# A change to a kernel

A Trainium2 kernel in raw Bass. Each change is traced through the code before it is run; then its result is given, and at the end why.

## The inputs

From the reference program:

~~~python
D_MODEL = 1024
BATCH = 1
SEQ = 512
DEPTH = 2
GRID_W = 64
CTX_LEN = 256
N_EVEN = (DEPTH + 1) // 2
N_ODD = DEPTH // 2
HEAD_DIM = 64
ATTN_HEADS = (D_MODEL // 2) // HEAD_DIM
ATTN_KV_HEADS = ATTN_HEADS // 4
ATTN_GROUP = ATTN_HEADS // ATTN_KV_HEADS
WINDOW = 128
ATTN_BLOCK = 128
ROPE_BASE = 10000.0
HGRN_EXPAND = 128
HGRN_WIDTH = D_MODEL // 2
HGRN_HEADS = HGRN_WIDTH // HGRN_EXPAND
HGRN_DK = HGRN_EXPAND
HGRN_DV = HGRN_EXPAND
CHUNK = 64
RET_HEADS = 4
RET_DK = D_MODEL // RET_HEADS
RET_DV = 2 * RET_DK
RET_BASE = 10000.0
FFN_HIDDEN = -(-8 * D_MODEL // (3 * 256)) * 256
A_Q = ATTN_HEADS * HEAD_DIM
A_KV = ATTN_KV_HEADS * HEAD_DIM
EVEN_PARTS = (('a_q', A_Q), ('a_k', A_KV), ('a_v', A_KV), ('b_q', HGRN_WIDTH), ('b_ff', HGRN_WIDTH),
              ('b_fb', HGRN_WIDTH), ('b_i', HGRN_WIDTH), ('b_g', HGRN_WIDTH))
EVEN_IN = A_Q + 2 * A_KV + 5 * HGRN_WIDTH
EVEN_OUT = A_Q + HGRN_HEADS * HGRN_DV
ODD_OUT = RET_HEADS * RET_DV
EPS = 1e-6
def setup_inputs(seed=0):
    out = dict(first_inputs(seed))
    for name, value in second_inputs(seed + 1).items():
        if name != "x":
            out[name + "_2"] = value
    return out
def setup_inputs(seed=0):
    import zlib
    import numpy as np
    out = dict(_drawn_inputs(seed))
    spreads = {}
    factors = {'norm_g': 3.002,
     'attn_qk_norm_g': 8.0,
     'attn_sink': 8.0,
     'hgrn_out_norm_g': 8.0,
     'hgrn_lb': 8.0,
     'conv_dw_b_2': 11.458,
     'conv_ln_b_2': 20.404,
     'diff_lambda_k2_2': 11.322,
     'post_mix_w_2': 4.056,
     'pre_mlp_w_2': 3.759,
     'post_mlp_w_2': 4.194,
     'conv_ln_w_2': 7.074,
     'diff_lambda_k1_2': 3.797,
     'diff_subln_w_2': 5.852,
     'delta_norm_w_2': 8.0}
    for name, (base, spread) in spreads.items():
        noise = np.random.default_rng([zlib.crc32(name.encode()), seed]).standard_normal(out[name].shape)
        drawn = base * np.exp(spread * noise) if base else spread * noise
        out[name] = jnp.asarray(drawn.astype(out[name].dtype))
    for name, factor in factors.items():
        out[name] = (out[name] * factor).astype(out[name].dtype)
    return out
~~~

## The kernel

This version passes the check below. Parts that the changes do not touch are left out, as marked.

~~~python
from contextlib import ExitStack
import math
import numpy as np
import concourse.bass as bass
from concourse import mybir
ALU = mybir.AluOpType
ACT = mybir.ActivationFunctionType
AXX = mybir.AxisListType.X
F32 = mybir.dt.float32
F32R = mybir.dt.float32r
F16, BF16 = mybir.dt.float16, mybir.dt.bfloat16
U32 = mybir.dt.uint32
# ... lines 13 to 69 left out
DIFF_DIM, DIFF_STACK = 32, 96
# ... lines 71 to 127 left out
    def wait(self, n=None):
# ... lines 129 to 137 left out
class Core:
    def __init__(self, nc, table, at):
# ... lines 140 to 143 left out
        self.parts = [(0, H0, at_word("stream", 0, H0)), (H0, C0, at_word("work", H0, C0)),
# ... lines 145 to 150 left out
        self.ps = nc.alloc_psum_tensor("banks", [P, 8, 512], F32)
# ... lines 152 to 184 left out
    def hold(self, bank, n):
        for _ in range(n):
            self.nc.tensor.matmul(self.ps[0:1, bank, 0:P], self.sb(ONES0, 1), self.ident(), start=True, stop=True)
# ... lines 188 to 199 left out
class Dense:
    def __init__(self, core, w, rhs, k_tiles, groups, col, segs, finish, split=False, widths=None):
        self.core, self.rhs, self.groups, self.col, self.segs, self.finish = core, rhs, groups, col, segs, finish
# ... lines 203 to 213 left out
    def load(self, sp, i, u):
        core, C = self.core, len(self.chunks)
        j, c = divmod(u, C)
# ... lines 217 to 250 left out
    def run(self, name, after=None, before=None, side=None):
        core, nc, C, B, G, K = self.core, self.core.nc, len(self.chunks), self.body, self.groups, self.K
# ... lines 253 to 282 left out
        def banks(j, f, third=False):
# ... lines 284 to 290 left out
        def wait_unit(eng, i, u):
            j, c = divmod(u, C)
# ... lines 293 to 312 left out
        def splitter(eng, weights, tiles, halves_done, tiles_done, first, second, next_halves, extra=None):
            def run(evacuate):
# ... lines 315 to 353 left out
                for u in range(n, units):
                    i, v = divmod(u, B * C)
# ... lines 356 to 370 left out
        with nc.Block() as block:
# ... lines 372 to 390 left out
            def _(pe):
# ... lines 392 to 480 left out
                def two_groups():
                    lag = before.LAG
                    for k in range(K + lag):
# ... lines 484 to 486 left out
                        if k == K + lag - 1:
                            before.squares_complete(pe)
                        if k >= lag:
                            group_tile(1, k - lag)
# ... lines 491 to 509 left out
                elif self.idle:
                    if len(self.segs) > 1:
                        pe.wait_ge(free[(G - 2) % 2], (G // 2 + 1) * 2 * releases)
                    core.hold(4 + (G - 2) % 2 * 2, self.idle)
# ... lines 514 to 519 left out
            def wait_tile(eng, i, n):
# ... lines 521 to 523 left out
                j, k = divmod(m, K) if m >= 0 else (-1, m + K)
# ... lines 525 to 721 left out
def opening_stage(core, nc, a, x_in, ctx_in, home, following):
# ... lines 723 to 755 left out
    with nc.Block() as block:
# ... lines 757 to 769 left out
        def _(pe):
# ... lines 771 to 796 left out
            for b in range(12):
                if b >= 4:
                    pe.wait_ge(turned_used, b - 4 + 2)
                for q in range(4):
                    k, t = divmod(b * 4 + q, 6)
# ... lines 802 to 875 left out
class Modulation:
# ... lines 877 to 879 left out
        self.core, self.nc, self.mod_w, self.first, self.groups = core, nc, mod_w, first, groups
        self.slots, self.sums, self.halves_at = slots, sums, halves_at
        self.before, self.opens = None, False
# ... lines 883 to 896 left out
    def load(self, sp, at):
        S = len(self.slots)
        if at == 0 and self.before is not None:
            sp.wait_ge(self.before.spread, 1)
        for m in self.halves(at):
            if m >= S:
                sp.wait_ge(self.step, self.OPS * (m - S + 1))
            layer, g = divmod(self.first + m // 2, 12)
# ... lines 905 to 907 left out
    def vector(self, dve, at):
        core, nc = self.core, self.nc
        for m in self.halves(at):
            q, h = divmod(m, 2)
# ... lines 912 to 931 left out
        nc, core = self.nc, self.core
# ... lines 933 to 953 left out
        core, nc = self.core, self.nc
# ... lines 955 to 964 left out
    N, ROWS = 5, 10
    def __init__(self, core, nc, mod):
        self.core, self.nc, self.mod = core, nc, mod
# ... lines 968 to 990 left out
        core = self.core
# ... lines 992 to 1020 left out
        core, nc = self.core, self.nc
# ... lines 1022 to 1053 left out
        core, nc = self.core, self.nc
# ... lines 1055 to 1060 left out
        core, nc = self.core, self.nc
# ... lines 1062 to 1081 left out
        core, nc = self.core, self.nc
# ... lines 1083 to 1096 left out
        core, nc = self.core, self.nc
# ... lines 1098 to 1115 left out
        self.core, self.wide, self.quarters = core, wide, 6 if wide else 4
# ... lines 1117 to 1142 left out
class ShiftNorm:
# ... lines 1144 to 1146 left out
    def __init__(self, core, nc, segs, gain, shift, scale, home, own=False):
        self.core, self.nc, self.segs, self.gain, self.shift, self.scale = core, nc, segs, gain, shift, scale
# ... lines 1149 to 1160 left out
    def ready(self, pe, k):
        if k in self.POOL:
            pe.wait_ge(self.pool_low, self.POOL.index(k) + 1)
# ... lines 1164 to 1176 left out
        nc, core = self.nc, self.core
# ... lines 1178 to 1189 left out
    def tensor(self, pe):
# ... lines 1191 to 1193 left out
        self.core.hold(7, 3)
# ... lines 1195 to 1198 left out
        self.core.hold(7, 13)
    def scalar(self, act):
        core, nc = self.core, self.nc
# ... lines 1202 to 1215 left out
        core = self.core
# ... lines 1217 to 1223 left out
        core, nc = self.core, self.nc
# ... lines 1225 to 1244 left out
class PlainNorm:
    SEMS = 16
    POOL = (1, 3, 5)
    LAG = 2
    def __init__(self, core, nc, gain, home, post=None):
        self.core, self.nc, self.gain, self.home, self.post = core, nc, gain, home, post
# ... lines 1251 to 1266 left out
    def new_x(self, eng, k):
        if k in self.POOL:
            eng.wait_ge(self.pool_moved, self.POOL.index(k) + 1)
# ... lines 1270 to 1275 left out
    def tensor(self, pe):
        if self.post:
            self.home.row_sums(self.nc, 5, self.home.total).then_inc(self.y_summed, 1)
            self.core.hold(7, 3)
            pe.wait_ge(self.y_rstd, 1)
            self.home.spread(self.nc, 0, self.places(4)).then_inc(self.y_spread, 1)
            self.core.hold(7, 16)
        else:
            self.home.row_sums(self.nc, 7, self.home.total).then_inc(self.summed, 1)
            self.core.hold(5, 4)
# ... lines 1286 to 1298 left out
        core, nc = self.core, self.nc
# ... lines 1300 to 1319 left out
        core = self.core
# ... lines 1321 to 1337 left out
        core, nc = self.core, self.nc
# ... lines 1339 to 1367 left out
def final_stage(core, nc, home, w, y, out):
    (summed, std_done, rstd_done, spread, scaled, moved, turned, copied, stored) = core.sems(9)
    tok = core.sb(U0, 4 * D).rearrange("p (t d) -> p t d", t=4)
    with nc.Block() as block:
        @block.tensor
        def _(pe):
            home.row_sums(nc, 5, home.total).then_inc(summed, 1)
            core.hold(7, 3)
            pe.wait_ge(rstd_done, 1)
            home.spread(nc, 0, [core.ps[:, 4, q * P:(q + 1) * P] for q in range(4)]).then_inc(spread, 1)
            core.hold(7, 20)
# ... lines 1379 to 1389 left out
        def _(act):
# ... lines 1391 to 1393 left out
            for n in range(8):
                half, t = divmod(n, 4)
# ... lines 1396 to 1415 left out
def group_norm(core, nc, name, groups, ones, count, segs, eps, then=None, scratch=T0):
# ... lines 1417 to 1485 left out
def head_norm(core, nc, name, items, pairs, count, segs, eps, then=None, scratch=T0):
    lo, w = min(s[0] for s in segs), sum(s[1] for s in segs)
    N, R, ns, Q = len(items), 2 if pairs else 1, len(segs), w // P
# ... lines 1489 to 1508 left out
    with nc.Block() as block:
# ... lines 1510 to 1531 left out
        def _(pe):
# ... lines 1533 to 1539 left out
            core.hold(7, 14)
# ... lines 1541 to 1586 left out
def window_stage(core, nc, tiles, kdup, vtok, ident16, mask16):
    steps = [(p, i) for p in range(4) for i in range(6)]
    N = len(steps)
# ... lines 1590 to 1592 left out
    (ctx_scored, scored, maxed, exped, normalised_even, normalised_odd, turned, turned_copied, weighted, out_done,
# ... lines 1594 to 1623 left out
    with nc.Block() as block:
        @block.tensor
        def _(pe):
            def scores(s):
                p, i = steps[s]
                ks, m0 = keys(i)
                n = len(ks)
                q = [tiles[p][f * HD:(f + 1) * HD, i * P:(i + 1) * P] for f in range(2)]
                k = [kdup[p // 2][f * HD:(f + 1) * HD] for f in range(2)]
                bank = lambda b, a, w: core.ps[:, (s % 2) * 3 + b, a:a + w]
                if s >= 2:
                    pe.wait_ge(exped, 2 * (s - 1))
                if n == 0:
                    nc.tensor.matmul(bank(1, 0, CTX), q[0], k[0][:, 0:CTX], start=True, stop=True)
                    nc.tensor.matmul(bank(2, 0, CTX), q[1], k[1][:, 0:CTX], start=True, stop=True).then_inc(scored, 1)
                    return
                lat = [bank(0, 512 - n * P, n * P), bank(2, 0, n * P)]
                near = slice(CTX + ks[0] * P, CTX + (ks[0] + n) * P)
                for f in range(2):
                    nc.tensor.matmul(lat[f], ident16, mask16[:, m0:m0 + n * P], start=True, stop=False)
                nc.tensor.matmul(bank(1, 0, CTX), q[0], k[0][:, 0:CTX], start=True, stop=True).then_inc(ctx_scored, 1)
                nc.tensor.matmul(lat[1], q[1], k[1][:, near], start=False, stop=True)
                nc.tensor.matmul(lat[0], q[0], k[0][:, near], start=False, stop=True)
                pe.wait_ge(ctx_scored, p * 4 + i - 1)
                nc.tensor.matmul(bank(1, CTX, CTX), q[1], k[1][:, 0:CTX], start=True, stop=True).then_inc(scored, 1)
            def turn(g):
# ... lines 1650 to 1653 left out
                if g >= 2:
                    pe.wait_ge(turned_copied, g - 1)
                if g - 2 in hosted:
                    pe.wait_ge(out_done, hosted[g - 2] + 1)
# ... lines 1658 to 1661 left out
            def weigh(s):
                p, _ = steps[s]
                n, kv = blocks(s), p // 2
                pe.wait_ge(turned_copied, first_chunk[s] + len(chunk_widths[n]))
                if out_chunk(s) - 2 in hosted:
                    pe.wait_ge(out_done, hosted[out_chunk(s) - 2] + 1)
# ... lines 1668 to 1674 left out
            scores(0)
            scores(1)
            for s in range(N):
                if s + 2 < N:
                    scores(s + 2)
                g = first_chunk[s]
                turn(g)
                if s:
                    weigh(s - 1)
# ... lines 1684 to 1686 left out
            weigh(N - 1)
        @block.scalar
        def _(act):
            def exps(s):
                L = blocks(s) * P
                act.wait_ge(maxed, s + 1)
                if s >= 2:
                    act.wait_ge(turned, first_chunk[s - 1])
                nc.scalar.activation(small(s, 3), small(s, 2), ACT.Exp)
                for f in range(2):
                    nc.scalar.activation(pr[s % 2][:, f * L:(f + 1) * L], span(s)[:, f, :], ACT.Exp,
                                         bias=small(s, 1)[:, f:f + 1], scale=HD ** -0.5,
                                         accum_out=small(s, 4)[:, f:f + 1]).then_inc(exped, 1)
            def copy(g):
# ... lines 1701 to 1704 left out
                nc.scalar.activation(pt[s % 2][:, b * P:(b + w) * P], core.ps[:, turn_bank(g), 0:w * P],
                                     ACT.Copy).then_inc(turned_copied, 1)
            exps(0)
            for s in range(N):
                if s + 1 < N:
                    exps(s + 1)
# ... lines 1711 to 1713 left out
        def _(dve):
            chain = Chain(dve, chain_s)
            def top(s):
                p, _ = steps[s]
                dve.wait_ge(scored, s + 1)
                if s >= 2:
                    dve.wait_ge(normalised_odd, s - 1)
                chain(nc.vector.reduce_max(small(s, 0), span(s), AXX))
                chain.wait()
                chain(nc.vector.scalar_tensor_tensor(out=small(s, 1), in0=small(s, 0), scalar=-HD ** -0.5,
                                                     in1=core.sb(SINK0 + 8 + 2 * p, 2), op0=ALU.mult, op1=ALU.min))
                chain.wait()
                nc.vector.tensor_tensor(small(s, 2), core.sb(SINK0 + 2 * p, 2), small(s, 1), ALU.add).then_inc(maxed, 1)
# ... lines 1727 to 1736 left out
            def out(s):
                p, i = steps[s]
                dve.wait_ge(weighted, s + 1)
                if s < N - 1:
                    dve.wait_ge(turned_copied, out_chunk(s) + 1)
                nc.vector.tensor_copy(tiles[p][:, i * P:(i + 1) * P], out_at(s)).then_inc(out_done, 1)
            top(0)
            for s in range(N):
                if s + 1 < N:
                    top(s + 1)
# ... lines 1747 to 1751 left out
def gla_stage(core, nc, name):
    NCH = T // CH
    orders = [list(range(NCH)), list(range(CTX // CH - 1, -1, -1)) + list(range(NCH - 1, CTX // CH - 1, -1))]
# ... lines 1755 to 1760 left out
    S = core.sb(o, NCH * P); o += NCH * P
# ... lines 1762 to 1780 left out
    with nc.Block() as block:
# ... lines 1782 to 1787 left out
        def _(act):
# ... lines 1789 to 1794 left out
            def exps(r):
                h, d = runs[r]
                act.wait_ge(cum_done, r + 1)
                if r >= 3:
                    act.wait_ge(outs_done, 2 * (r - 2))
                nc.scalar.activation(DEC[r % 3], ch3(CU)[:, :, at_end[d]], ACT.Exp)
                nc.scalar.activation(QS[r % 3], CU, ACT.Exp).then_inc(e_done, 1)
                if r >= 2:
                    act.wait_ge(prod_done, 3 * (r - 1))
                    act.wait_ge(kd_done, r - 1)
                nc.scalar.activation(KK[r % 2], core.u(10 + 4 * d + h), ACT.Identity, bias=core.col(LBV0 + 4 + h),
                                     scale=core.col(NLBV0 + h)).then_inc(kk_done, 1)
                act.wait_ge(k_done, 2 * r + 1)
                if r >= 2:
                    act.wait_ge(scored, r - 1)
                nc.scalar.activation(KE[r % 2], QE[r % 2], ACT.Exp, scale=-1.0).then_inc(e_done, 1)
                act.wait_ge(e_done, 4 * r + 2)
                nc.scalar.activation(QE[r % 2], QE[r % 2], ACT.Exp).then_inc(e_done, 1)
                act.wait_ge(k_done, 2 * r + 2)
                nc.scalar.activation(KDC[r % 2], KDC[r % 2], ACT.Exp).then_inc(e_done, 1)
# ... lines 1815 to 1825 left out
            exps(0)
            exps(1)
            for r in range(R):
# ... lines 1829 to 1831 left out
                if r + 2 < R:
                    exps(r + 2)
# ... lines 1834 to 1934 left out
        def _(pe):
            def scores(r):
                h, d = runs[r]
                pe.wait_ge(prod_done, 3 * r + 3)
                for c in range(NCH):
                    for e in range(2):
                        s0 = c * CH + e * CH // 2
                        a, w = ((CH // 2, CH // 2) if (d, e) == (0, 1) else (0, CH // 2) if (d, e) == (1, 0) else (0, CH))
                        t0 = c * CH + a
                        p0 = (c % 2) * CH + e * CH // 2
                        o0 = (c // 2) * CH + a
                        mm = nc.tensor.matmul(core.ps[p0:p0 + CH // 2, 2, o0:o0 + w], KE[r % 2][:, s0:s0 + CH // 2],
                                              QE[r % 2][:, t0:t0 + w], start=True, stop=True)
                mm.then_inc(scored, 1)
# ... lines 1949 to 1963 left out
            core.hold(7, 22)
            scores(0)
            turn(0)
            for r, (h, d) in enumerate(runs):
# ... lines 1968 to 1986 left out
                if r + 1 < R:
                    scores(r + 1)
# ... lines 1989 to 1997 left out
    both = [(0, CTX), (CTX, SEQ)]
# ... lines 1999 to 2002 left out
class OddHeads(Dense):
# ... lines 2004 to 2013 left out
        core, s = self.core, u % SLOTS
        cols = self.col(0, u)
        sp.dma_start(core.slot(s)[:, 0:KD, 0:GW], self.w[:, 0:KD, cols:cols + GW]).then_inc(core.ring_ready[s], 16)
    def run_heads(self, out0, following, before):
        core, nc, N = self.core, self.core.nc, self.UNITS
# ... lines 2019 to 2029 left out
        bank = lambda u, f, seg: core.ps[:, 4 * seg + (u % 2) * 2 + f, 0:(SEQ, CTX)[seg]]
# ... lines 2031 to 2051 left out
        with nc.Block() as block:
# ... lines 2053 to 2070 left out
            def _(pe):
# ... lines 2072 to 2106 left out
                def scores(h, j):
                    if j >= 2:
                        pe.wait_ge(weighted, 6 * h + j - 1)
                    elif h and j == 1:
                        pe.wait_ge(std_done, h)
                    jc = slice(j * P, (j + 1) * P)
                    for n in range(2):
                        kh, qh = k_high(h, n)[:, jc], q_high(h, n)
                        nc.tensor.matmul(s_bank(j), k_low[n][:, jc], qh, start=(n == 0), stop=False)
                        nc.tensor.matmul(s_bank(j), kh, q_low[n], start=False, stop=False)
                        mm = nc.tensor.matmul(s_bank(j), kh, qh, start=False, stop=(n == 1))
                    mm.then_inc(scored, 1)
# ... lines 2119 to 2131 left out
                def retention(h):
                    pe.wait_ge(qk_low, 4 * h + 4)
                    for j in range(8):
                        if j < 6:
                            scores(h, j)
# ... lines 2137 to 2231 left out
            def _(dve):
# ... lines 2233 to 2262 left out
                def weigh(h, j):
# ... lines 2264 to 2294 left out
                for h in range(ODD_H):
# ... lines 2296 to 2313 left out
                    weigh(h, 0)
                    for j in range(1, 6):
# ... lines 2316 to 2318 left out
                        weigh(h, j)
# ... lines 2320 to 2355 left out
class Convolutions:
# ... lines 2357 to 2364 left out
        self.core, self.nc, self.l, self.a, self.pl = core, nc, l, a, pl
# ... lines 2366 to 2383 left out
    def evacuated(self, eng, t):
        at = IN2_ORDER.index(t // 2)
# ... lines 2386 to 2402 left out
        core, nc, l = self.core, self.nc, self.l
# ... lines 2404 to 2470 left out
        core, nc, pl = self.core, self.nc, self.pl
# ... lines 2472 to 2499 left out
        core, nc, l = self.core, self.nc, self.l
# ... lines 2501 to 2559 left out
        core, nc = self.core, self.nc
# ... lines 2561 to 2607 left out
class DeltaPlan:
    def __init__(self, core):
# ... lines 2610 to 2628 left out
        for _ in range(2):
            self.run.append({n: take(w) for n, w in (("d", 512), ("vn", 256), ("s", 256))})
            self.run[-1].update({n: [take(512) for _ in range(3)] for n in ("at", "qg")})
            self.run[-1].update({n: [take(256), take(256)] for n in ("rv", "kd")})
# ... lines 2633 to 2640 left out
        self.both = [u2(core, 2), u2(core, 3)]
# ... lines 2642 to 2644 left out
def mixer_stage(core, nc, a, l, pl):
    LV, H, DD = 7, 6, DIFF_DIM
    lam0 = 0.8 - 0.6 * math.exp(-0.3 * l)
    (prep_in, row_read, diff_done, low_done, high_done, e_ready, qg_done, at_exp, e_exp, betas_in, e_scaled, at_masked,
# ... lines 2649 to 2651 left out
     subtracted, turned, turned_copied, weighted, out_done, chain_s, loads_in, kv_copied) = core.sems(51)
# ... lines 2653 to 2668 left out
    level_of = lambda h, lv: h * LV + lv
    masked_of = lambda h, lv: h * (LV - 1) + lv
    moved_at = lambda h, lv: h * (2 * LV - 1) + 2 * lv + 1
    done_at = lambda h, lv: h * (2 * LV - 1) + min(2 * lv + 2, 2 * LV - 1)
    turned_at = lambda h, lv: h * (2 * LV - 2) + 2 * lv - 1
    saved_at = lambda h, lv: h * (2 * LV - 2) + 2 * lv
    unit_at = lambda h: 2 * h + 1 if h else 2
    full_at = lambda h: min(2 * h + 4, 2 * H + 1)
    c64 = lambda ap: ap.rearrange("p (c n) -> p c n", n=HD)
    def width(lv):
        return 32 if lv in (2, 3, 4) else HD
    def tile(ap, lv, c, e):
        w = width(lv)
        first = c * HD + e * w % HD
        return ap[e * w:(e + 1) * w, first:first + w]
    def unit(lv, e):
        w = width(lv)
        return core.ident()[e * w:(e + 1) * w, e * w:(e + 1) * w]
    def mixed(h, lv):
        return pl.mixed[h % 2] if lv in (0, 1, 3, 5) else pl.spare
    def mixed_next(h, lv):
        return mixed(h, lv + 1) if lv else mixed(h, 0)
    def moved(ap, lv):
        if lv == 5:
            return c64(ap)[:, :, 32:64]
        b = 1 << lv
        return ap.rearrange("p (n r) -> p n r", r=4 * b)[:, :, b:3 * b]
    def stayed(ap, lv):
        if lv == 5:
            return c64(ap)[:, :, 0:32]
        b = 1 << lv
        return bass.AP(tensor=ap.tensor, offset=ap.offset, ap=[ap.ap[0], [4 * b, 256 // (4 * b)], [3 * b, 2], [1, b]])
    def u_of(h, d, c):
        return pl.u[h % 2][:, d * 512 + c * P:d * 512 + (c + 1) * P]
    def half(h):
        return slice((h % 2) * HD, (h % 2 + 1) * HD)
    def order(d):
        return range(4) if d == 0 else range(3, -1, -1)
    steps = [(h, i) for h in range(6) for i in range(4)]
    N = len(steps)
    slots = LV * (H + 1)
    split_at = {1: 1, 11: 2}
# ... lines 2711 to 2719 stand in the diff
        @block.sync
        def _(sp):
            sp.dma_start(pl.pairs, core.const("pairs")).then_inc(loads_in, 16)
            sp.dma_start(pl.dist, core.const("dist")).then_inc(loads_in, 16)
            for n, name in enumerate(("diff_lambda_q1_2", "diff_lambda_k1_2", "diff_lambda_q2_2", "diff_lambda_k2_2")):
                sp.dma_start(pl.lamv[:, n * 32:(n + 1) * 32], a[name][l].partition_broadcast(P)).then_inc(loads_in, 16)
            for h in range(H):
                t = h // 2
                sp.wait_ge(pair_low, 2 * t + 2)
                if h >= 2:
                    sp.wait_ge(scored, 8 * (h - 1))
                parts = [(pl.high[n].bitcast(F32), tiles_of(n, t)) for n in range(2)]
                for m in range(2):
                    mp = (2 * h + m) % 4
                    for n, (high, low) in enumerate(parts):
                        for place, src in enumerate(((low, high, high), (high, low, high))[n]):
                            sp.dma_start(pl.stack[h % 2][m][n][place * DD:(place + 1) * DD].bitcast(F32),
                                         src[mp * DD:(mp + 1) * DD]).then_inc(stack_in[h % 2], 16)
        @block.tensor
        def _(pe):
            def prepare(h, step):
                hh = half(h)
                q, k = u2(core, 13 + h // 2), u2(core, 16 + h // 2)
                if step == 0:
                    if h:
                        pe.wait_ge(at_done, 2 * h)
                elif step < 3:
                    pe.wait_ge(diff_done, 2 * h + step)
                else:
                    pe.wait_ge(s_ready, h + 1)
                for c in range(4):
                    if step < 2:
                        g = cols(pl.gsum, h, step)[:, c:c + 1].broadcast_to([P, P])
                        mm = nc.tensor.transpose(prep_bank[:, cc(c)], g, core.ident())
                    else:
                        mm = nc.tensor.matmul(prep_bank[:, cc(c)], k[hh, cc(c)], (k if step == 2 else q)[hh, cc(c)],
                                              start=True, stop=True)
                mm.then_inc(prep_in, 1)
            def pairs(h, lv):
                if lv < LV - 1:
                    pe.wait_ge(level_masked, masked_of(h, lv) + 1)
                if lv == 0:
# ... lines 2762 to 2816 left out
                mm.then_inc(vn_sum, 1)
            def results(h, n):
                hh = half(h)
                if n == 0:
                    pe.wait_ge(at_done, 2 * h + 2)
                    if h >= 2:
                        pe.wait_ge(o_copied, h - 1)
                pe.wait_ge(vn_copied, 8 * h + 2 * n + 2)
                if n < 3:
                    for d in range(2):
                        R, c = pl.run[d], order(d)[n]
                        mm = nc.tensor.matmul(ds_bank(d, hh), R["kd"][h % 2][:, ch(c)], R["vn"][:, ch(n)], start=True,
                                              stop=True)
                    mm.then_inc(ds_done, 1)
                for d in range(2):
                    R, c = pl.run[d], order(d)[n]
                    nc.tensor.matmul(out_bank[hh, cc(c)], R["vn"][:, ch(n)], R["at"][h % 3][:, cc(c)],
                                     start=(n == 0 and d == 0), stop=False, skip_group_check=True)
            def results_of_states(h):
                hh = half(h)
                pe.wait_ge(qg_done, 2 * h + 2)
                for n in range(1, 4):
                    for d in range(2):
                        R, c = pl.run[d], order(d)[n]
                        mm = nc.tensor.matmul(out_bank[hh, cc(c)], R["s"][hh, (n - 1) * HD:n * HD],
                                              R["qg"][h % 3][hh, cc(c)], start=False, stop=(n == 3 and d == 1),
                                              skip_group_check=True)
                mm.then_inc(o_done, 1)
            def before(h, lv):
                if h:
                    if lv in (0, 2, 5):
                        values(h - 1, (0, 2, 5).index(lv) if lv < 5 else 3)
                    if lv in (1, 4):
                        results(h - 1, (0, 2)[lv // 4])
                    if lv == 3:
                        states_seen(h - 1, 2)
            def behind(h, lv):
                if h < H - 1 and lv in (1, 2, 4, 5):
                    prepare(h + 1, (1, 2, 4, 5).index(lv))
                if h:
                    if lv in (1, 4):
                        states_seen(h - 1, (1, 3)[lv // 4])
                    if lv in (2, 5):
# ... lines 2860 to 2866 stand in the diff
                pe.wait_ge(stack_in[h % 2], STACKED * (h // 2 + 1))
                for m in range(2):
                    if s:
                        pe.wait_ge(maxed, 2 * s - 1 + m)
                    q, k = pl.stack[h % 2][m]
                    nc.tensor.matmul(score_bank(m), q[:, i * P:(i + 1) * P], k, start=True, stop=True).then_inc(scored, 1)
            def turn_step(s, part):
# ... lines 2874 to 2880 stand in the diff
                    mm = nc.tensor.transpose(turn_bank[:, cc(j)], pl.both[s % 2][:, cc(2 * part + j)], core.ident())
                mm.then_inc(turned, 1)
# ... lines 2883 to 2895 stand in the diff
                    for s, work in ((step_at(t, 0), scores), (step_at(t, 3), lambda s: turn_step(s, 1))):
                        if s is not None:
                            work(s)
            def turn_kv(b):
                if b >= 3:
                    pe.wait_ge(kv_copied, b - 2)
                for c in range(4):
                    mm = nc.tensor.transpose(kv_bank(b)[:, cc(c)], u2(core, 16 + b)[:, cc(c)], core.ident())
                mm.then_inc(tokens_turned, 1)
            prepare(0, 0)
            for b in range(3):
                for q in range(4):
                    mm = nc.tensor.transpose(core.ps[:, 5 + b, cc(q)], u2(core, 10 + b)[:, cc(q)], core.ident())
                mm.then_inc(tokens_turned, 1)
            core.hold(0, 6)
            prepare(0, 1)
            for b in range(3):
                turn_kv(b)
            core.hold(0, 10)
            prepare(0, 2)
            for b in range(3, 5):
                turn_kv(b)
            core.hold(0, 12)
            prepare(0, 3)
# ... lines 2920 to 2928 stand in the diff
                    if h < H and lv:
                        turn(h, lv)
                    if h < H and t:
                        pairs(h, lv)
                    before(h, lv)
# ... lines 2934 to 2939 stand in the diff
                    attend(t, 1)
                    if h == H:
                        core.hold(1, 3)
        @block.scalar
        def _(act):
            def row_exp(h, d):
                act.wait_ge(prep_in, 4 * h + d + 1)
                nc.scalar.activation(pl.run[d]["qg"][h % 3][half(h)], prep_bank[half(h)], ACT.Exp).then_inc(row_read, 1)
            def low_exp(h, d):
                at = pl.run[d]["at"][h % 3]
                act.wait_ge(low_done, 2 * h + d + 1)
                nc.scalar.activation(at, at, ACT.Exp).then_inc(at_exp, 1)
            def decay_exp(h):
                e = pl.run[0]["d"]
                act.wait_ge(e_ready, h + 1)
                nc.scalar.activation(e, e, ACT.Exp, scale=-1.0).then_inc(e_exp, 1)
            def prepare(h, step):
                if step < 2:
                    row_exp(h, step)
                if step == 1:
                    low_exp(h, 0)
                if step == 2:
                    decay_exp(h)
                    low_exp(h, 1)
            def turned_copy(h, lv):
                act.wait_ge(u_turned, masked_of(h, lv))
                nc.scalar.activation(pl.x, x_bank, ACT.Copy).then_inc(x_done, 1)
            def pairs_copy(h, lv):
                act.wait_ge(pt_done, level_of(h, lv) + 1)
                nc.scalar.activation(pl.pt, pairs_bank, ACT.Copy).then_inc(pt_copied, 1)
            def save(h, lv):
                act.wait_ge(u_done, done_at(h, lv - 1))
                if lv == 1 and h:
                    act.wait_ge(u_ready, full_at(h - 1))
                nc.scalar.activation(moved(mixed_next(h, lv), lv), moved(pl.same[h % 2], lv), ACT.Copy).then_inc(x_done, 1)
            def full(h):
                act.wait_ge(u_done, done_at(h, LV - 2))
                rows = slice(HD, P)
                for d, ap in enumerate((pl.same[h % 2], mixed(h, LV - 1))):
                    ins = nc.scalar.activation(c4(pl.u[h % 2][rows, d * 512:(d + 1) * 512])[:, :, HD:P], c64(ap[rows]), ACT.Copy)
                ins.then_inc(x_done, 1)
            def near(h):
                act.wait_ge(s_ready, h + 1)
# ... lines 2983 to 2991 left out
                nc.scalar.activation(u2(core, 19 + h // 2)[hh], out_bank[hh], ACT.Copy).then_inc(o_copied, 1)
            def copy_kv(b):
                act.wait_ge(tokens_turned, 3 + b + 1)
                nc.scalar.activation(kv_at(b), c4(kv_bank(b)), ACT.Copy).then_inc(kv_copied, 1)
            def split(t):
                if t:
                    for loaded in stack_in:
                        act.wait_ge(loaded, STACKED * t)
                for n in range(2):
                    nc.scalar.activation(pl.high[n], tiles_of(n, t), ACT.Copy,
                                         scale=(core.col(QSCALE0 + t), 1.0)[n]).then_inc(pair_high, 1)
            def exps(s):
                for m in range(2):
                    p = pl.pr[s % 2][:, m * SEQ:(m + 1) * SEQ]
                    act.wait_ge(maxed, 2 * s + m + 1)
                    nc.scalar.activation(p, p, ACT.Exp, bias=sc(s, 2 + m, 1), scale=-1.0,
                                         accum_out=sc(s, 4 + m, 1)).then_inc(exped, 1)
            def rescale(s):
                act.wait_ge(inverted, s + 1)
                second = pl.pr[s % 2][:, SEQ:]
                nc.scalar.activation(second, second, ACT.Copy, scale=sc(s, 7, 1)).then_inc(rescaled, 1)
            def copy(s, part):
                act.wait_ge(turned, 2 * s + part + 1)
                if part == 0 and s >= 2:
                    act.wait_ge(weighted, s - 1)
                nc.scalar.activation(pl.at[s % 2][:, two(part)], turn_bank, ACT.Copy).then_inc(turned_copied, 1)
            def out(s):
                h, i = steps[s]
                act.wait_ge(weighted, s + 1)
                nc.scalar.activation(u2(core, 4 + h // 2)[half(h), cc(i)], weigh_bank(half(h)), ACT.Copy).then_inc(out_done, 1)
            row_exp(0, 0)
            split(0)
            row_exp(0, 1)
            copy_kv(0)
            copy_kv(1)
            decay_exp(0)
            copy_kv(2)
            low_exp(0, 0)
            low_exp(0, 1)
            copy_kv(3)
            copy_kv(4)
            near(0)
# ... lines 3034 to 3040 stand in the diff
                    copy(step_at(t, 4), 1)
                if h < H and lv:
                    turned_copy(h, lv)
                    pairs_copy(h, lv)
                    if lv < LV - 1:
                        save(h, lv)
                    else:
                        full(h)
                    if lv == 5 and h < H - 1:
                        near(h + 1)
                if step_at(t, 2) is not None:
                    rescale(step_at(t, 2))
                if step_at(t, 3) is not None:
                    copy(step_at(t, 3), 0)
                if step_at(t, 4) is not None:
                    out(step_at(t, 4))
                if step_at(t, 1) is not None:
                    s = step_at(t, 1)
                    exps(s)
                    if s in split_at:
                        split(split_at[s])
                if lv == 0 and h > 1:
                    outputs(h - 2)
                if h < H - 1 and lv in (1, 2, 3):
                    prepare(h + 1, lv - 1)
            outputs(H - 1)
        @block.gpsimd
        def _(pool):
            def betas(h, d):
                if h:
                    pool.wait_ge(e_scaled, h)
                nc.gpsimd.tensor_tensor(c4(pl.bm[d]), mat(pl.cum[1 - d]), bc(cols(pl.beta, h, d), P),
                                        ALU.mult).then_inc(betas_in, 1)
            def betas_sum(h):
                pool.wait_ge(betas_in, 3 * h + 2)
                nc.gpsimd.tensor_tensor(pl.bm[0], pl.bm[0], pl.bm[1], ALU.add).then_inc(betas_in, 1)
            def scale_decay(h):
                e = pl.run[0]["d"]
                pool.wait_ge(betas_in, 3 * h + 3)
                pool.wait_ge(e_exp, 2 * h + 1)
                nc.gpsimd.tensor_tensor(e, e, pl.bm[0], ALU.mult).then_inc(e_scaled, 1)
            def mask_at(h, d):
                at = pl.run[d]["at"][h % 3]
                pool.wait_ge(at_exp, 2 * h + d + 1)
                nc.gpsimd.tensor_tensor(c4(at), c4(at), mat(pl.cum[d]), ALU.mult).then_inc(at_masked, 1)
            def operands(h, d):
                R = pl.run[d]
                kt = c4(pl.kt)[:, :, h * HD:(h + 1) * HD]
                vt = c4(pl.vt)[:, :, h * HD:(h + 1) * HD]
                if h == 0:
                    pool.wait_ge(kv_copied, 6)
                if h >= 2:
                    pool.wait_ge(o_done, h - 1)
                nc.gpsimd.tensor_tensor(c4(R["rv"][h % 2]), vt, bc(cols(pl.beta, h, d), HD), ALU.mult)
                nc.gpsimd.tensor_tensor(c4(R["kd"][h % 2]), kt, bc(cols(pl.ekd, h, d), HD), ALU.mult).then_inc(ops_done, 1)
            def identity(h):
                pool.wait_ge(u_ready, 1)
                for ap in (pl.same[h % 2], pl.mixed[h % 2]):
                    ins = nc.gpsimd.tensor_copy(c64(ap), mat(pl.unit))
                ins.then_inc(u_ready, 1)
            def masked_level(h, lv):
# ... lines 3102 to 3104 left out
                if m >= 3:
                    before, at = divmod(m - 3, LV - 1)
# ... lines 3107 to 3122 left out
            pool.wait_ge(loads_in, 96)
# ... lines 3124 to 3127 left out
            for h in range(H):
                for lv in range(LV):
# ... lines 3130 to 3133 left out
                    elif lv > 4 and h < H - 1:
                        masked_level(h + 1, lv - 5)
                    if h < H - 1:
# ... lines 3137 to 3151 left out
        def _(dve):
# ... lines 3153 to 3167 left out
            def lambdas_difference():
                dve.wait_ge(lam_s, 2)
                chain(nc.vector.tensor_tensor(core.col(NLAM), core.col(GX0 + 33), core.col(GX0 + 32), ALU.subtract))
                chain.wait()
                chain(nc.vector.tensor_scalar(core.col(NLAM), core.col(NLAM), -lam0, None, ALU.add))
                chain.wait()
            def top(s):
                h, i = steps[s]
                far = pl.dist[:, 3 * P - i * P:3 * P - i * P + SEQ]
                if s >= 2:
                    dve.wait_ge(subtracted, s - 1)
                for m in range(2):
                    dve.wait_ge(scored, 2 * s + m + 1)
                    nc.vector.tensor_tensor_reduce(out=pl.pr[s % 2][:, m * SEQ:(m + 1) * SEQ], in0=score_bank(m), in1=far,
                                                   scale=SLOPES[h], scalar=3.0e38, op0=ALU.add, op1=ALU.min,
                                                   accum_out=sc(s, 2 + m, 1)).then_inc(maxed, 1)
# ... lines 3184 to 3210 left out
            def queries(h, d):
                hh, qg = half(h), pl.run[d]["qg"][h % 3]
                nc.vector.tensor_tensor(qg[hh], qg[hh], u2(core, 13 + h // 2)[hh], ALU.mult).then_inc(qg_done, 1)
# ... lines 3214 to 3217 left out
            def query_gram(h):
                dve.wait_ge(prep_in, 4 * h + 4)
                for d in range(2):
                    at = pl.run[d]["at"][h % 3]
                    dve.wait_ge(at_masked, 2 * h + d + 1)
                    nc.vector.tensor_tensor(at, at, prep_bank, ALU.mult).then_inc(at_done, 1)
            def update(h, lv):
                same, old, new = pl.same[h % 2], mixed(h, lv), mixed_next(h, lv) if lv < LV - 1 else None
                if lv == 0:
                    dve.wait_ge(u_ready, unit_at(h))
                    dve.wait_ge(pt_done, level_of(h, lv) + 1)
                else:
                    dve.wait_ge(xu_done, masked_of(h, lv))
                if lv == LV - 1:
                    for d in range(2):
                        rows = slice(d * HD, (d + 1) * HD)
                        ins = nc.vector.tensor_scalar(c4(pl.u[h % 2][rows, d * 512:(d + 1) * 512])[:, :, ch(1 - d)],
                                                      c64(products_bank[rows]), -1.0, None, ALU.mult)
                    ins.then_inc(u_done, 1)
                    return
                if lv:
                    dve.wait_ge(x_done, saved_at(h, lv))
                out = products_bank if lv else pairs_bank
                nc.vector.tensor_tensor(moved(same, lv), moved(old, lv), moved(out, lv), ALU.subtract).then_inc(u_done, 1)
                nc.vector.tensor_tensor(stayed(new, lv), stayed(old, lv), stayed(out, lv), ALU.subtract).then_inc(u_done, 1)
            def corrected(h, n):
                dve.wait_ge(seen, 3 * h + n)
                for d in range(2):
                    R, c = pl.run[d], order(d)[n]
                    rv = R["rv"][h % 2][:, ch(c)]
                    dve.wait_ge(ops_done, 2 * h + d + 1)
                    nc.vector.scalar_tensor_tensor(out=rv, in0=seen_bank(d), scalar=cols(pl.nbge, h, d)[:, c:c + 1], in1=rv,
                                                   op0=ALU.mult, op1=ALU.add).then_inc(rv_done, 1)
            def values(h, n):
                dve.wait_ge(vn_sum, 4 * h + n + 1)
                for d in range(2):
                    nc.vector.tensor_copy(pl.run[d]["vn"][:, ch(n)], vn_bank(d)).then_inc(vn_copied, 1)
            def states(h, n):
                hh = half(h)
                dve.wait_ge(ds_done, 3 * h + n + 1)
                for d in range(2):
                    R, c = pl.run[d], order(d)[n]
                    m = 6 * h + 2 * n + d
                    if n == 0:
                        nc.vector.tensor_copy(R["s"][hh, 0:HD], ds_bank(d, hh)).then_inc(s_done, 1)
                    else:
                        dve.wait_ge(s_done, m - 1)
                        nc.vector.scalar_tensor_tensor(out=R["s"][hh, n * HD:(n + 1) * HD],
                                                       in0=R["s"][hh, (n - 1) * HD:n * HD],
                                                       scalar=cols(pl.gl, h, d)[hh, c:c + 1], in1=ds_bank(d, hh),
                                                       op0=ALU.mult, op1=ALU.add).then_inc(s_done, 1)
            def copy_v(b):
                dve.wait_ge(tokens_turned, b + 1)
                nc.vector.tensor_copy(pl.vt_diff.rearrange("p (q c) -> p q c", c=DIFF_W)[:, :, b * P:(b + 1) * P],
                                      core.ps[:, 5 + b, :].rearrange("p (q c) -> p q c", c=P)).then_inc(v_copied, 1)
            differences(0, 0)
            low(0, 0)
            exponents(0, 0)
            copy_v(0)
            differences(0, 1)
            low(0, 1)
            exponents(0, 1)
            copy_v(1)
# ... lines 3281 to 3297 stand in the diff
                if step_at(t, 1) is not None:
                    top(step_at(t, 1))
                if step_at(t, 2) is not None:
                    invert(step_at(t, 2))
                if h:
                    if lv in (0, 2, 5):
                        values(h - 1, (0, 2, 5).index(lv) if lv < 5 else 3)
                    if lv in (1, 4):
                        states(h - 1, (0, 2)[lv // 4])
                    if lv == 3:
                        corrected(h - 1, 2)
                if ahead and lv == 2:
                    low(h + 1, 0)
                    exponents(h + 1, 0)
                if ahead and lv == 3:
                    low(h + 1, 1)
                    exponents(h + 1, 1)
                if ahead and lv in (4, 5):
# ... lines 3316 to 3321 stand in the diff
                    differences(h + 1, lv - 1)
                if h:
                    if lv in (1, 4):
                        corrected(h - 1, (1, 3)[lv // 4])
                    if lv == 2:
                        states(h - 1, 1)
                    if lv == 3:
                        values(h - 1, 2)
                if ahead and lv == 4:
                    key_gram(h + 1)
                if ahead and lv == 5:
                    query_gram(h + 1)
                if step_at(t, 1) in split_at:
                    split(split_at[step_at(t, 1)])
def second_in(core, nc, a, l, lat, plain):
    return Dense(core, a["w_in_2"][l], core.h, KD, 13, lambda ib, j: IN2_ORDER[ib + j] * GW, lat,
                 Scaled(core, nc, lambda g, f: U0 - CTX + IN2_ORDER[g] * 2 * SEQ + f * SEQ),
                 widths={IN2_ORDER.index(12): IN2 - 12 * GW})
def second_layer(core, nc, a, l, lat, plain, into, following, home, before, y):
    view = lambda t: lat_view(core, t)
    y_view = lambda k: core.sb(Y0 - CTX + k * SEQ, T)
    y_at = lambda g, f: Y0 - CTX + g * 2 * SEQ + f * SEQ
    cat = (0, 1, 4, 5, 6, 19, 20, 21)
    pl = DeltaPlan(core)
    into.run(f"in2_{l}", before=before, side=Convolutions(core, nc, l, a, pl))
    mixer_stage(core, nc, a, l, pl)
    out = Dense(core, a["w_out_2"][l], lambda k: view(cat[k]), KD, 4, plain(0), lat,
                CopySum(core, nc, y_at, home), split=True)
    head_norm(core, nc, "sub_dn", [(view(4 + t), view(4 + t), SUBG, None) for t in range(3)] +
              [(view(19 + t), view(19 + t), PV0 + ROW_DN + l, view(22 + t)) for t in range(3)],
              True, HD, lat, EPSD, then=out)
    up = Dense(core, a["w_ff1_2"][l], core.h, KD, D_FF // GW, plain(0), lat, ScaledSquaredRelu(core, nc, U0))
    up.third = True
    out.idle = 6
    out.run(f"out2_{l}", after=up)
    down = Dense(core, a["w_ff2_2"][l], view, D_FF // P, 4, plain(0), lat,
                 CopySum(core, nc, y_at, home), split=True)
    down.idle = 6
    up.run(f"ff1_{l}", after=down, before=PlainNorm(core, nc, PV0 + ROW_PREMLP + 8 * l, home,
                                                    (PV0 + ROW_POSTMIX + 8 * l, y_view)))
    if following is not None:
        following.third = True
# ... lines 3364 to 3370 left out
    core = Core(nc, table, at)
    ctx_seg, lat_seg = (0, CTX), (CTX, SEQ)
    both, lat = [lat_seg, ctx_seg], [lat_seg]
# ... lines 3374 to 3416 left out
    before = PlainNorm(core, nc, PV0 + ROW_PREMIX, narrow)
    for l in range(2):
        before = second_layer(core, nc, a, l, lat, plain, into[l], into[1] if l == 0 else None, narrow, before, y)
# ... lines 3420 to 3441 left out
~~~

## The check

Each version is built for the chip and then run in the instruction-level simulator with its race detector on. The run must end, and the outputs must be finite and agree with the reference within bounds. A version can fail by a data race, a semaphore race, a deadlock, NaN or inf, wrong values, a read of memory that it has not written, or a refusal by the build. The simulator fills memory that was never written with NaN and refuses most reads of bytes that still belong to an earlier tile.

## Change 1, to the kernel above

~~~diff
--- before.py
+++ after.py
@@ -2711,9 +2711,9 @@
     STACKED = 16 * 12
     sc = lambda s, c, w=2: core.sb(GX0 + (s % 2) * 8 + c, w)
     tiles_of = lambda n, t: u2(core, 4 + 3 * n + t)
+    begins = [2 + s for s in range(N)]
     def step_at(t, lag):
-        s, odd = divmod(t + 2 - lag, 2)
-        return s if odd == 0 and 0 <= s < N else None
+        return begins.index(t - lag) if t - lag in begins else None
     kv_bank = lambda b: core.ps[:, (4, 3, 1)[b % 3], :]
     kv_at = lambda b: c4(pl.kt if b < 3 else pl.vt)[:, :, (b % 3) * P:(b % 3 + 1) * P]
     with nc.Block() as block:
@@ -2860,7 +2860,7 @@
                         results(h - 1, (1, 3)[lv // 5])
                     if lv == 3:
                         values(h - 1, 2)
-                    if lv == 5:
+                    if lv == (6 if h < H else 5):
                         results_of_states(h - 1)
             def scores(s):
                 h, i = steps[s]
@@ -2874,7 +2874,7 @@
                 if part == 0:
                     pe.wait_ge(subtracted, s + 1)
                     if s:
-                        pe.wait_ge(out_done, s)
+                        pe.wait_ge(turned_copied, 2 * s)
                 else:
                     pe.wait_ge(turned_copied, 2 * s + 1)
                 for j in range(2):
@@ -2883,13 +2883,15 @@
             def weigh(s):
                 h, i = steps[s]
                 pe.wait_ge(turned_copied, 2 * s + 2)
+                if s:
+                    pe.wait_ge(out_done, s)
                 for j in range(4):
                     mm = nc.tensor.matmul(weigh_bank(half(h)), pl.vt_diff[:, j * DIFF_W + h * HD:j * DIFF_W + (h + 1) * HD],
                                           pl.at[s % 2][:, cc(j)], start=(j == 0), stop=(j == 3))
                 mm.then_inc(weighted, 1)
             def attend(t, place):
                 if place == 0:
-                    for s, work in ((step_at(t, 3), lambda s: turn_step(s, 0)), (step_at(t, 4), weigh)):
+                    for s, work in ((step_at(t, 4), weigh), (step_at(t, 3), lambda s: turn_step(s, 0))):
                         if s is not None:
                             work(s)
                 else:
@@ -2920,9 +2922,6 @@
             pairs(0, 0)
             turn_kv(5)
             pe.wait_ge(v_copied, 3)
-            pe.wait_ge(loads_in, 96)
-            scores(0)
-            core.hold(7, 14)
             for h in range(H + 1):
                 for lv in range(LV):
                     t = level_of(h, lv)
@@ -2934,6 +2933,8 @@
                     attend(t, 0)
                     if h == H:
                         core.hold(1, 3)
+                    if 0 < t < 5:
+                        core.hold(7, 4)
                     if h < H and lv:
                         products(h, lv)
                     behind(h, lv)
@@ -3034,7 +3035,6 @@
             copy_kv(5)
             act.wait_ge(lam_s, 1)
             nc.scalar.activation(core.sb(GX0 + 32, 2), core.sb(GX0 + 32, 2), ACT.Exp).then_inc(lam_s, 1)
-            exps(0)
             for t in range(slots):
                 h, lv = divmod(t, LV)
                 if step_at(t, 4) is not None:
@@ -3281,17 +3281,12 @@
             copy_v(2)
             split(0)
             key_gram(0)
-            update(0, 0)
             dve.wait_ge(loads_in, 96)
             lambdas()
             for u in pl.u:
                 nc.vector.memset(c4(u[HD:P, 0:512])[:, :, 0:HD], 0.0)
                 nc.vector.memset(c4(u[0:HD, 512:1024])[:, :, HD:P], 0.0)
-            top(0)
-            lambdas_difference()
-            query_gram(0)
-            for d in range(2):
-                queries(0, d)
+            update(0, 0)
             for t in range(slots):
                 h, lv = divmod(t, LV)
                 ahead = h < H - 1
@@ -3316,6 +3311,11 @@
                     queries(h + 1, lv - 4)
                 if h < H and t:
                     update(h, lv)
+                if t == 1:
+                    query_gram(0)
+                    lambdas_difference()
+                if t in (2, 3):
+                    queries(0, t - 2)
                 if step_at(t, 2) is not None:
                     subtract(step_at(t, 2))
                 if ahead and lv in (1, 2):
~~~

### Trace

1. Hunks in order.
 - `begins = [2 + s ...]`: step s now starts at slot 2+s (was 2s-2). All 24 attention steps move.
 - `results_of_states(h-1)`: lv 5 to lv 6 while h < H. Touches `out_bank`, `o_done`.
 - `turn_step(s, 0)`: the wait `out_done >= s` becomes `turned_copied >= 2*s`.
 - `weigh(s)`: gains `out_done >= s`. In `attend`, weigh now precedes turn.
 - PE prologue loses `loads_in >= 96`, `scores(0)` and `hold(7, 14)`. `hold(7, 4)` is added for t = 1..4.
 - ACT prologue loses `exps(0)`.
 - DVE: `update(0, 0)` moves later. `top(0)` leaves the prologue. `query_gram(0)` and `lambdas_difference()` go to t = 1, `queries(0, d)` to t = 2, 3.

2. Schedule by hand. Slot t holds scores(t-2), top/exps(t-3), invert/rescale/subtract(t-4), turn(t-5), weigh/out(t-6). First: scores(0) at t=2, top(0) at t=3, turn(0) at t=5, weigh(0) at t=6. Middle: t=16 has scores(14), turn(11), weigh(10). Last: weigh(23) at t=29, inside 49 slots. Each step is found once at each lag.

3. Do the stacks still arrive? Head 2 needs `scored >= 8` (step 3, t=5) and split(1) (t=4); scores(8) is at t=10. Head 3 needs 16 (t=9) and is used at t=14. Head 4 needs 24 (t=13) and split(2) (exps(11), t=14), used at t=18. Head 5 needs 32 (t=17), used at t=22. ACT's split(2) needs head 3 loaded, which hangs on t=9. No cycle here.

4. Moved prologue. `prepare(1, 0)` in PE slot 1 waits `at_done >= 2`. DVE gives it in `query_gram(0)` after `update(0, 1)`, whose products(0,1) PE issued before `behind`. The prep bank is read before `prepare(1, 0)` may write it. NLAM is ready at t=1, before invert(0) at t=4. `queries(0, 1)` at t=3 precedes PE's `qg_done >= 2` at t=13. The dropped `loads_in` wait on PE guarded no PE operand shown in `scores`; DVE keeps its own before `top`. These close.

5. `results_of_states` at lv 6: `outputs(h-2)` runs at the next lv 0, after `o_done`. R["s"] is rewritten only after `ds_done` of the next head, which PE issues later, and MATMULs complete in order. The pool wait `o_done >= h-1` is in `operands`, whose loop place is left out; slot 6 needs no masked level that slot 5 did not, so no cycle shows.

6. Deadlock in the attention pipe? At slot t, weigh(t-6) needs copy(t-6,1), first on ACT in slot t, and out(t-7), ACT slot t-1. turn(t-5,0) needs subtract(t-5), DVE slot t-1. ACT's copy(t-5,0) needs that turn. scores(t-2) needs top(t-3), early in DVE slot t. All available. The old `out_done >= s` in turn_step(s, 0) would have cycled, because ACT does copy(t-5,0) before out(t-6); the diff removes it.

7. What did the removed wait cover? Three things are possible: reuse of `weigh_bank`, reuse of `turn_bank`, and a PSUM bank common to both. The first is restored by `out_done >= s` in weigh, the second by `turned_copied >= 2*s`. The third has no replacement. At t=6, PE issues weigh(0), turn(1,0), then scores(4) and turn(1,1). turn(1,1) waits `turned_copied >= 3`, given by copy(1,0). ACT order is copy(1,0), then out(0), which reads `weigh_bank`. Nothing orders out(0) with turn(1,1), and out(0) certainly comes after turn(1,0).

8. Do the two share a bank? The definitions are left out, so the printed users are counted. Full banks: `prep_bank` (four cc), two score banks (512 wide), `out_bank` (four cc). Four banks remain for pairs, x, products, seen, vn, ds, turn and weigh. ACT reads x while PE writes pairs, so those two need different banks. DVE reads seen/vn/ds while PE writes levels, so that chain needs another. One bank remains, for both turn and weigh. Putting weigh beside pairs, x or the chain would have let the old out(s) read meet unordered PE writes. The old protocol fits a shared bank: weigh waits for both copies, and turn waits for out. `hold(7, 4)` for t < 5, stopping exactly where turn begins, suggests bank 7. This is an inference, but a tight one.

9. Consequence if shared. turn(s+1,1) writes all 128 partitions with PE, while out(s) reads `half(h)` of the same bank with ACT. The Trainium skill's PSUM page states that two engines on one bank and quadrant at once collide, even at disjoint columns, and must be guarded by bank. If the columns also overlap, turn(1,0) overwrites what out(0) has yet to read.

10. Holds: t = 1..4 write bank 7 at partition 0. Scores cannot live there, since the old `hold(7, 14)` followed scores(0) with top(0) reading. Turn starts at t=5 on the same queue, so nothing shown collides.

11. Remaining two-deep buffers: top(s) keeps `subtracted >= s-1`, and copy(s,0) keeps `weighted >= s-1`. `pl.both` is guarded in the omitted `subtract` text, which stays undecided.

12. Weighing: stacks, prologue moves and semaphore progress hold up. The weak place is the lost ordering of ACT's out(s) before PE's turn_step(s+1), first met at t=6, with an inferred common bank. The forecast is a PSUM access race there, with the unseen bank map as the main doubt.

Verdict before the run: it fails with a data race (chance of passing: 40 in 100).

### Result

The version failed with a data race.

~~~text
PsumBankConflict: PSUM bank conflict (core 0): PE WRITE(banks) and the earlier Activation READ(banks) both use PSUM bank 7, partitions 0-31, and nothing orders them: the earlier instruction is Activation instruction #1062 and engine PE is only synchronized with Activation instructions through #1061.
Prior Instruction I-21268 : ACT Activation wait:S[stage1_46]>=1 out=[dt.float32@kept_51_set+3520:[[22480, 64], [1, 128]]] in=[dt.float32@banks_set+3840:[[4096, 64], [1, 128]], 0, 1, 0] func=ActivationFunctionType.Copy  update:S[stage1_47]++1
Current Instruction I-19033 :  PE Matmult wait:S[stage1_45]>=3 out=[dt.float32@banks_set+3584:[[4096, 128], [1, 128]]] in=[dt.float32@kept_51_set:[[22480, 128], [1, 128]], dt.float32@kept_51_set+3264:[[22480, 128], [1, 128]]] start_tensor_calc=True stop_tensor_calc=True is_transpose=True tile_size=(128, 128) tile_position=(0, 0) 
~~~

## Trying a fix

Step 7 found it: `turn_step(1, 1)` waits `turned_copied >= 3`, PE's `S[stage1_45]>=3`, which covers Activation only through #1061, `copy(1, 0)`. The unordered #1062 is `out(0)`. Offsets 3584 and 3840 confirm bank 7, with disjoint columns. Part 1 must also wait for `out(s - 1)`.

~~~diff
--- before.py
+++ after.py
@@ -2878,4 +2878,6 @@
                 else:
                     pe.wait_ge(turned_copied, 2 * s + 1)
+                    if s:
+                        pe.wait_ge(out_done, s)
                 for j in range(2):
                     mm = nc.tensor.transpose(turn_bank[:, cc(j)], pl.both[s % 2][:, cc(2 * part + j)], core.ident())
~~~

`out_done >= s` orders part 1 after `out(s - 1)`. Part 0 is already safe: `copy(s, 0)` waits for it and precedes `out(s - 1)`. No cycle arises, since `weigh(s - 1)` and part 0 are issued earlier on PE. The main risk is a fault hidden until later slots, such as the left-out Pool place of `operands` waiting on the delayed `o_done`; a pass remains more likely. Chance of passing: 77 in 100.

The patched version passed the check.

The pass bears out that ordering `out(s - 1)` before `turn_step(s, 1)` removes the race, and no second fault shows; the patched version was not run on a chip. It cures the fault and keeps the new schedule. It gives up the overlap of `out(s - 1)` with the second pair of transposes. The `out_done` wait in `weigh` is now redundant, since part 1 of the same step comes first on PE. The forecast's worry over `operands` rested on left-out lines.

## Why change 1 failed

The deciding rule, from the Trainium skill's PSUM page and the message, is that two engines must be ordered per bank and quadrant, disjoint columns included. Before the change, `out_done >= s` in part 0 of `turn_step` protected part 1 too, by PE's queue order. By that page a chip is harmed when the accesses overlap: PSUM_COLLISION, status 1004 and mostly wrong data for the reader (not run).

The trace in hindsight. The forecast was right. Step 7 decided it: it named `turn_step(1, 1)` against `out(0)`, exactly the reported pair, and step 9 supplied the per-bank rule. One detail of step 1 is false: not all 24 attention steps move, since `2 + s` equals the old `2s - 2` at s = 4, so step 4 still starts at slot 6. The later steps do not rest on it.

Step 8 rested on left-out bank definitions and inferred bank 7 from the holds and the old wait; the message confirms it. The offsets settle step 9's open condition: the turn and weigh columns are disjoint, so what is shared is the bank on the same partitions.

Step 6's remark that the old wait would have cycled holds for part 0, because `copy(s, 0)` comes before `out(s - 1)` on ACT. In part 1 the same wait closes no cycle, as the patched version shows. Step 5's placement of the Pool wait and step 11's `pl.both` guard also rested on left-out lines; the patched version leaves both as they are and passes.

To carry over. When a pipeline is tightened and a PE wait on another engine's read is swapped for a narrower one, check every access by another engine to the PSUM bank and quadrant that PE writes next, not only those to its columns. Then check that engine's queue order, since the release may come from the instruction just before the unguarded read.
